# A change to a kernel

A Trainium2 kernel in raw Bass. Each change is traced through the code before it is run; then its result is given, and at the end why.

## The inputs

From the reference program:

~~~python
D_MODEL = 1024
BATCH = 1
SEQ = 2048
DEPTH = 1
CHUNK = 64
Q_BLOCK = 128
N_MEM = 256
EPS = 1e-6
ROPE_THETA = 500000.0
SB_HEADS = 8
SB_HEAD_DIM = D_MODEL // 16
SB_WIDTH = SB_HEADS * SB_HEAD_DIM
DF_HEADS = 4
DF_QK_DIM = D_MODEL // 32
DF_V_DIM = 2 * DF_QK_DIM
DF_WIDTH = DF_HEADS * DF_V_DIM
DF_ROT_DIMS = DF_QK_DIM // 4
MEM_HEADS = 4
MEM_HEAD_DIM = D_MODEL // 16
MEM_WIDTH = MEM_HEADS * MEM_HEAD_DIM
MIX_WIDTH = SB_WIDTH + DF_WIDTH + MEM_WIDTH
PROJ_SIZES = (SB_WIDTH, SB_WIDTH, SB_WIDTH, SB_WIDTH,
              2 * DF_HEADS * DF_QK_DIM, 2 * DF_HEADS * DF_QK_DIM,
              DF_WIDTH, DF_WIDTH,
              MEM_WIDTH, MEM_WIDTH)
PROJ_WIDTH = sum(PROJ_SIZES)
kernel_name = 'hymba_stickbreak_diffattn_memxattn_block'
_drawn_inputs = setup_inputs
def setup_inputs(seed: int = 0) -> dict:
    key = jax.random.key(seed)
    ks = jax.random.split(key, 12)
    f32 = jnp.float32
    x = jax.random.normal(ks[0], (BATCH, SEQ, D_MODEL), f32)
    mem = jax.random.normal(ks[1], (BATCH, N_MEM, D_MODEL), f32)
    offset = jax.random.randint(ks[2], (BATCH, 1), 0, 4096, dtype=jnp.int32)
    positions = (offset + jnp.arange(SEQ, dtype=jnp.int32)[None, :]).astype(jnp.int32)
    w_in = jax.random.normal(ks[3], (DEPTH, D_MODEL, PROJ_WIDTH), f32) * D_MODEL ** -0.5
    w_mem_kv = jax.random.normal(ks[4], (DEPTH, D_MODEL, 2 * MEM_WIDTH), f32) * D_MODEL ** -0.5
    w_out = jax.random.normal(ks[5], (DEPTH, MIX_WIDTH, D_MODEL), f32) * MIX_WIDTH ** -0.5
    g_pre = 1.0 + 0.02 * jax.random.normal(ks[6], (DEPTH, D_MODEL), f32)
    g_post = 1.0 + 0.02 * jax.random.normal(ks[7], (DEPTH, D_MODEL), f32)
    g_mem = 1.0 + 0.02 * jax.random.normal(ks[8], (DEPTH, D_MODEL), f32)
    g_subln = 1.0 + 0.02 * jax.random.normal(ks[9], (DEPTH, DF_V_DIM), f32)
    df_lambda = 0.1 * jax.random.normal(ks[10], (DEPTH, 4, DF_QK_DIM), f32)
    return {'x': x, 'mem': mem, 'positions': positions, 'w_in': w_in, 'w_mem_kv': w_mem_kv,
            'w_out': w_out, 'g_pre': g_pre, 'g_post': g_post, 'g_mem': g_mem,
            'g_subln': g_subln, 'df_lambda': df_lambda}
def setup_inputs(seed=0):
    import zlib
    import numpy as np
    out = dict(_drawn_inputs(seed))
    spreads = {}
    factors = {'g_post': 4.056, 'g_mem': 8.0, 'g_subln': 5.688, 'df_lambda': 4.744}
    for name, (base, spread) in spreads.items():
        noise = np.random.default_rng([zlib.crc32(name.encode()), seed]).standard_normal(out[name].shape)
        drawn = base * np.exp(spread * noise) if base else spread * noise
        out[name] = __import__('jax').numpy.asarray(drawn.astype(out[name].dtype))
    for name, factor in factors.items():
        out[name] = (out[name] * factor).astype(out[name].dtype)
    return out
~~~

## The kernel

This version passes the check below. Parts that the changes do not touch are left out, as marked.

~~~python
from contextlib import ExitStack
import math
import numpy as np
import concourse.bass as bass
from concourse import mybir
F32 = mybir.dt.float32
F32R = mybir.dt.float32r
BF16 = mybir.dt.bfloat16
I32 = mybir.dt.int32
ACT = mybir.ActivationFunctionType
ALU = mybir.AluOpType
AXX = mybir.AxisListType.X
P = 128
D = 1024
S = 2048
DC = D // P
SB = S // P
TQ = 512
NT = S // TQ
NMEM = 256
EPS = 1e-6
HD = 64
SB_H, DF_H, M_H = 8, 4, 4
DQ = 32
V_W = (SB_H + DF_H) * HD
WIDE, NARROW = 256, 128
N_V, N_G = V_W // WIDE, D // WIDE
C_SB = N_V + N_G
C_MK = C_SB + SB_H
C_X = C_MK + 4
# ... lines 31 to 34 left out
SB_STEPS = [(t, kb, max(0, kb - 4 * t)) for t in range(NT) for kb in range(4 * t + 4)]
N_ST = len(SB_STEPS)
SB_LAST = {t: max(i for i, s in enumerate(SB_STEPS) if s[0] == t) for t in range(NT)}
Z_BANK = (0, 1, 2, 3, 6)
SB_LEAD = 5
# ... lines 40 to 53 stand in the diff
GROUPS = (4, 4, 3, 3, 3)
GROUP_AT = tuple(sum(GROUPS[:g]) for g in range(len(GROUPS)))
N_GR = len(GROUPS)
# ... lines 57 to 74 left out
def build(nc, x, mem, positions, w_wide, w_narrow, w_out, g_pre, g_post, g_mem, g_subln,
          df_lambda, const_sq, const_col, out):
    ctx = ExitStack()
    with ctx:
        def sb(name, shape, dt, stack=ctx):
            return stack.enter_context(nc.sbuf_tensor(name, shape, dt))
        def sem(name):
            return ctx.enter_context(nc.semaphore(name))
# ... lines 83 to 87 left out
        rot_scr = dram("rot_scr", (2, P, S))
        qk_scr = dram("qk_scr", (DF_H, 2, P, S))
        ident = sb("ident", [P, P], F32)
        negtri = sb("negtri", [P, P], F32R)
        rotperm = sb("rotperm", [P, P], F32)
# ... lines 93 to 98 left out
        qk_scale = sb("qk_scale", [P, 1], F32)
        w_raw = sb("w_raw", [P, DC * WIDE], F32)
# ... lines 101 to 109 left out
        ring = sb("ring", [P, 6, TQ], F32)
        v1 = sb("v1", [P, SB, HD + 1], F32)
        acc = sb("acc", [P, 2, 4, HD], F32)
        ps = ctx.enter_context(nc.psum_tensor("ps", [P, 8, 512], F32))
        with ExitStack() as first:
# ... lines 115 to 126 left out
            with ExitStack() as a:
                sb_s = sb("sb_s", [P, S], F32R, a)
                sb_ma = sb("sb_ma", [P, S], F32R, a)
                sb_mb = sb("sb_mb", [P, S], F32R, a)
                sp_hi = sb("sp_hi", [P, 4, TQ], F32R, a)
            with ExitStack() as a:
# ... lines 133 to 138 stand in the diff
                with ExitStack() as b:
                    qm_hi = sb("qm_hi", [P, S], F32R, b)
                    qm_lo = sb("qm_lo", [P, S], F32R, b)
        with ExitStack() as last:
            wo_hi = sb("wo_hi", [P, DC, D], F32R, last)
            wo_lo = sb("wo_lo", [P, DC, D], F32R, last)
            with ExitStack() as a:
                df_qk = [[sb(f"df_{n}{u}", [P, 2, S], F32R, a) for n in ("q", "k")] for u in range(2)]
                df_q, df_k = ([df_qk[u][n] for u in range(2)] for n in range(2))
# ... lines 148 to 156 left out
        mem_x, mem_h, mem_g = (ring[:, 2 * i:2 * i + 2, :].rearrange("p a b -> p (a b)") for i in range(3))
# ... lines 158 to 163 left out
        def raw(cols, dc):
            return w_raw[:, dc * cols:(dc + 1) * cols]
        spare = w_hl[:, 2 * DC * NARROW:].rearrange("p (a u n) -> p a u n", a=2, u=2)
        hi_tmp, lo_tmp = spare[:, 0], spare[:, 1]
        X_SUM, X_SRC = 4, 5
# ... lines 169 to 174 stand in the diff
            return small[:, 128 + 20 * (s % 3) + k:128 + 20 * (s % 3) + k + n]
        def df_rc(b):
# ... lines 177 to 184 stand in the diff
            return small[:, 8 + 8 * k + 4 * u:8 + 8 * k + 4 * u + n]
        const_in, const_ok = sem("const_in"), sem("const_ok")
        x_in = [sem(f"x_in{u}") for u in range(4)]
        x_sq, x_var, x_ln, x_y0, x_nr, h_rows = (sem(n) for n in ("x_sq", "x_var", "x_ln", "x_y0", "x_nr", "h_rows"))
        ht_ps, ht_hi_ok, ht_lo_ok = sem("ht_ps"), sem("ht_hi_ok"), sem("ht_lo_ok")
        w_raw_in, w_hi_ok, w_lo_ok, w_free = sem("w_raw_in"), sem("w_hi_ok"), sem("w_lo_ok"), sem("w_free")
        vg_ps, vg_ok, vg_e, vg_ch = sem("vg_ps"), sem("vg_ok"), sem("vg_e"), sem("vg_ch")
        vg_out = [sem("vg_out0"), sem("vg_out1")]
        pos_in, trig_ch, trig_val, trig_out = sem("pos_in"), sem("trig_ch"), sem("trig_val"), sem("trig_out")
        sp_ps, sp_act, sp_dve = sem("sp_ps"), sem("sp_act"), sem("sp_dve")
        sb_z, sb_e, sb_ln, sb_sp, sb_hi, sb_lo, sb_cum, sb_w, sb_o, sb_acc, sb_ch = (
            sem("sb_" + n) for n in ("z", "e", "ln", "sp", "hi", "lo", "cum", "w", "o", "acc", "ch"))
        sb_zero = sem("sb_zero")
        sb_v, sb_yout = [sem("sb_v0"), sem("sb_v1")], [sem("sb_yout0"), sem("sb_yout1")]
        mm_in, mm_sq, mm_ch, mm_ln, mm_y0, mm_h, mm_ps, mm_hi, mm_lo, mm_kv, mm_ka, mm_kd = (
            sem("mm_" + n) for n in ("in", "sq", "ch", "ln", "y0", "h", "ps", "hi", "lo", "kv", "ka", "kd"))
        x_pj, m_qhi, m_qlo = sem("x_pj"), sem("m_qhi"), sem("m_qlo")
# ... lines 202 to 209 stand in the diff
        df_z, df_mn, df_b, df_e, df_st, df_kap = (sem("df_" + n) for n in ("z", "mn", "b", "e", "st", "kap"))
        df_p2s, df_a, df_t, df_at_a, df_at_d, df_o = (
            sem("df_" + n) for n in ("p2s", "a", "t", "at_a", "at_d", "o"))
        df_oc, df_ot, df_ob, df_sq, df_ss, df_f, df_var, df_ln, df_y0, df_nr, df_r, df_g, df_yok = (
            sem("df_" + n) for n in ("oc", "ot", "ob", "sq", "ss", "f", "var", "ln", "y0", "nr", "r", "g", "yok"))
        df_pad = [sem("df_pad0"), sem("df_pad1")]
        pool_go = sem("pool_go")
        lam_ch, lam_e = sem("lam_ch"), sem("lam_e")
        wo_in, wo_hi_ok, wo_lo_ok, gpost_in = [sem("wo_in0"), sem("wo_in1")], sem("wo_hi_ok"), sem("wo_lo_ok"), sem("gpost_in")
        o_xr, o_out = ([sem(f"o_{n}{u}") for u in range(2)] for n in ("xr", "out"))
        o_in = [sem(f"o_in{u}") for u in range(4)]
        o_yg, o_tps, o_thi, o_tlo, o_ps, o_sq, o_ch, o_var, o_ln, o_y0, o_nr, o_n, o_fin = (
            sem("o_" + n) for n in ("yg", "tps", "thi", "tlo", "ps", "sq", "ch", "var", "ln", "y0", "nr", "n", "fin"))
# ... lines 223 to 225 left out
        w_raw_n = w_raw[:, 0:DC * NARROW]
        @block.sync
        def _(sp):
# ... lines 229 to 234 left out
            sp.dma_start(lam_in, df_lambda.broadcast_to((P, 4 * DQ))).then_inc(const_in, 16)
# ... lines 236 to 247 left out
            sp.dma_start(w_raw[:], w_wide[0]).then_inc(w_raw_in, 16)
            load_x(3)
            for i in range(1, SB + 7):
                if i + 3 < SB:
                    load_x(i + 3)
                if i == 6:
                    sp.wait_ge(w_lo_ok, DC)
                    sp.dma_start(w_raw[:], w_wide[1]).then_inc(w_raw_in, 16)
# ... lines 256 to 262 left out
            for c in range(1, N_V):
                sp.wait_ge(w_lo_ok, c * DC + DC)
                sp.dma_start(w_raw[:], w_wide[c + 1]).then_inc(w_raw_in, 16)
                for b in range(8):
                    store_v(c, b)
            def store_gates(c):
                for b in range(8):
                    sp.wait_ge(vg_ok, c * 8 + (N_V * 8 + 8 + b + 1))
                    for r in range(2):
                        s = (2 * b + r) * P
                        sp.dma_start(gate_scr[s:s + P, bass.ts(c, WIDE)],
                                     ring[:, b % 2, r * WIDE:(r + 1) * WIDE]).then_inc(vg_out[b % 2], 16)
            with sp.Fori(0, N_G - 1) as c:
                sp.wait_ge(w_lo_ok, c * DC + (N_V + 1) * DC)
                sp.dma_start(w_raw[:], w_wide[c + (N_V + 1)]).then_inc(w_raw_in, 16)
# ... lines 278 to 281 left out
            sp.dma_start(rot_scr[0], turns[:]).then_inc(trig_out, 16)
            sp.dma_start(rot_scr[1], trig[:]).then_inc(trig_out, 16)
# ... lines 284 to 289 left out
            def stick(h, more):
                sp.wait_ge(w_lo_ok, h * DC + (C_SB + 1) * DC)
                sp.dma_start(w_raw_n, w_narrow[h + 1]).then_inc(w_raw_in, 16)
                for t in range(NT):
                    if t == NT - 1 and more:
                        sp.wait_ge(sb_o, h * N_ST + (1 + SB_STEPS.index((NT - 1, 4, 0))))
# ... lines 296 to 308 left out
            sp.wait_ge(mm_h, 1)
            sp.dma_start(mem_x, mem[P:2 * P, :]).then_inc(mm_in, 16)
            for c in range(C_MK, C_X + 1):
# ... lines 312 to 323 stand in the diff
                sp.wait_ge(df_hi, f + 1)
                sp.dma_start(qk_scr[h, 0, :, cols], hi_tmp[:, f % 2, :].bitcast(F32)).then_inc(qk_out[f % 2], 16)
                sp.wait_ge(df_lo, f + 1)
                sp.dma_start(qk_scr[h, 1, :, cols], lo_tmp[:, f % 2, :].bitcast(F32)).then_inc(qk_out[f % 2], 16)
            def load_qk(h):
                u, half = h % 2, S // 2
                for part, dst, row, first in ((0, df_k, 2 * DQ, 0), (0, df_q, 0, half), (1, df_k, 2 * DQ, half), (2, df_q, 0, 0)):
                    cols = slice(first, first + half)
                    for r, hl in enumerate((0, 1, 0) if dst is df_k else (0, 0, 1)):
                        sp.dma_start(dst[u][r * DQ:(r + 1) * DQ, :, cols].bitcast(F32),
                                     qk_scr[h, hl, row:row + 2 * DQ, cols].rearrange("(m p) s -> p m s", m=2)
                                     ).then_inc(df_in[u][part], 16)
# ... lines 336 to 342 stand in the diff
                    sp.wait_ge(w_lo_ok, (C_X + k) * DC)
                    sp.dma_start(w_raw_n, w_narrow[C_X + k - C_SB]).then_inc(w_raw_in, 16)
                i = slot - 3
                if 0 <= i < N_MT:
                    sp.wait_ge(m_y, i + 1)
                    c0, qb = (SB_H + DF_H + 2 * (i // SB)) * HD, i % SB
                    sp.dma_start(y_scr[qb * P:(qb + 1) * P, c0:c0 + 2 * HD].rearrange("p (a d) -> p a d", a=2),
                                 acc[:, i % 2, 0:2, :]).then_inc(m_yout[i % 2], 16)
# ... lines 351 to 365 stand in the diff
                if k >= 2:
                    sp.wait_ge(wo_lo_ok, k - 1)
                sp.dma_start(w_raw[:, (k % 2) * D:(k % 2 + 1) * D], w_out[k * P:(k + 1) * P, :]).then_inc(wo_in[k % 2], 16)
            def load_y(i):
                row, first = OUT_ROWS[i], (DF_H - 1) * SB // 4
                if i == 0:
                    for q in range(2):
                        sp.wait_ge(sb_yout[q], 1 + 16 * SB_H * NT // 2)
                        sp.wait_ge(m_yout[q], 16 * N_MT // 2)
# ... lines 375 to 427 left out
        def _(pe):
# ... lines 429 to 437 left out
            def first_chunk(t):
# ... lines 439 to 442 left out
                dst = ps[:, 4 + b % 4, r * WIDE:(r + 1) * WIDE]
# ... lines 444 to 459 left out
            with pe.Fori(1, N_V + N_G) as c:
                for b in range(8):
                    pe.wait_ge(vg_ok, c * 8 + (b + 1))
                    for r in range(2):
                        s = (2 * b + r) * P
                        dst = ps[:, b, r * WIDE:(r + 1) * WIDE]
# ... lines 466 to 474 left out
            def project(c, n, bank, done, part=None):
                for dc in range(DC) if part is None else range(2 * part, 2 * part + 2):
                    if n == 0:
                        pe.wait_ge(w_lo_ok, c * DC + (dc + 1))
                    cols = slice(n * TQ, (n + 1) * TQ)
                    pe.matmul(ps[:, bank, :], w_hi(NARROW, dc), ht_hi[:, dc, cols], start=(dc == 0), stop=False)
                    pe.matmul(ps[:, bank, :], w_hi(NARROW, dc), ht_lo[:, dc, cols], start=False, stop=False)
                    mm = pe.matmul(ps[:, bank, :], w_lo(NARROW, dc), ht_hi[:, dc, cols], start=False, stop=(dc == DC - 1))
                    if n == NT - 1 and dc < DC - 1:
                        mm.then_inc(w_free, 1)
                if part in (None, 3):
                    mm.then_inc(done, 1)
# ... lines 487 to 558 left out
            for k in range(4):
                if k >= 2:
                    pe.wait_ge(mm_ka, k - 1)
                    pe.wait_ge(mm_kd, 2)
                for dc in range(DC):
                    pe.wait_ge(w_lo_ok, (C_MK + k) * DC + dc + 1)
                    for b in range(2 if k >= 2 else 1):
                        first, end = dc == 0, dc == DC - 1
                        if k < 2:
                            dst, rows = ps[:, 2 + k, 0:NMEM], slice(0, NMEM)
                            pe.matmul(dst, w_hi(NARROW, dc), mt_hi[:, dc, rows], start=first, stop=False)
                            pe.matmul(dst, w_hi(NARROW, dc), mt_lo[:, dc, rows], start=False, stop=False)
                            mm = pe.matmul(dst, w_lo(NARROW, dc), mt_hi[:, dc, rows], start=False, stop=end)
                        else:
                            dst, rows = ps[:, 2 * k + b, 0:P], slice(b * P, (b + 1) * P)
                            pe.matmul(dst, mt_hi[:, dc, rows], w_hi(NARROW, dc), start=first, stop=False)
                            pe.matmul(dst, mt_hi[:, dc, rows], w_lo(NARROW, dc), start=False, stop=False)
                            mm = pe.matmul(dst, mt_lo[:, dc, rows], w_hi(NARROW, dc), start=False, stop=end)
                    if dc < DC - 1:
# ... lines 578 to 594 stand in the diff
            for i in range(N_MT + 2):
                if i < N_MT:
                    p, qb = i // SB, i % SB
# ... lines 598 to 603 stand in the diff
                        pe.matmul(dst, qm_hi[half, cols], km_hi[half, p, :], start=True, stop=False)
                        pe.matmul(dst, qm_hi[half, cols], km_lo[half, p, :], start=False, stop=False)
                        mm = pe.matmul(dst, qm_lo[half, cols], km_hi[half, p, :], start=False, stop=True)
# ... lines 607 to 625 stand in the diff
                for e in X_AT[i - 1]:
                    if e in X_D:
                        x_exchange(X_D.index(e))
                for e in X_AT[i]:
                    x_project(e)
            def df_scores(s, j):
                if s >= N_SL:
                    return
# ... lines 634 to 639 stand in the diff
                    part = (0, 1, 4).index(j)
                    pe.wait_ge(df_in[u][part], (96, 48, 48)[part] * (s // 16 + 1))
                if U >= 3:
                    pe.wait_ge(df_e, U - 2)
                for g in range(-(-keys // TQ)):
                    w = min(TQ, keys - g * TQ)
                    mm = pe.matmul(ps[:, 2 * (j % 3) + g, 0:w], df_q[u][:, m, row * P:(row + 1) * P],
                                   df_k[u][:, m, first + g * TQ:first + g * TQ + w], start=True, stop=True)
# ... lines 648 to 722 left out
            def out_products(i):
                u = i % 2
                pe.wait_ge(o_tlo, 2 * i + 2)
                for g in range(2):
                    if i >= 2:
                        pe.wait_ge(o_n, 2 * (i - 2) + g + 1)
                    dst, cols = ps[:, 4 + 2 * u + g, :], slice(g * 512, (g + 1) * 512)
# ... lines 730 to 743 left out
        def _(act):
# ... lines 745 to 823 left out
            def sb_log(h, i):
                j0 = SB_STEPS[i % N_ST][2]
                act.wait_ge(sb_e, h * N_ST + (i + 1))
                nc.scalar.activation(ring[:, i % 4, j0 * P:], ring[:, i % 4, j0 * P:], ACT.Ln, bias=1.0).then_inc(sb_ln, 1)
            def sb_exp_w(h, i):
# ... lines 829 to 832 left out
                nc.scalar.activation(ring[:, 4 + i % 2, j0 * P:], ps[:, Z_BANK[i % 5], j0 * P:], ACT.Exp).then_inc(sb_w, 1)
            def sb_stack_hi(h, n, k):
                cols = slice(n % NT * TQ, (n % NT + 1) * TQ)
                act.wait_ge(sp_ps, h * NT + (n + 1))
                dst, src, scale = ((sb_ma[0:HD, cols], ps[0:HD, 7, :], HD ** -0.5), (sb_s[HD:P, cols], ps[HD:P, 7, :], 1.0),
                                   (sb_ma[HD:P, cols], ps[0:HD, 7, :], HD ** -0.5))[k]
                nc.scalar.activation(dst, src, ACT.Copy, scale=scale).then_inc(sp_act, 1)
# ... lines 840 to 865 left out
            for b in range(2):
# ... lines 867 to 871 left out
                if b:
# ... lines 873 to 875 left out
                    nc.scalar.activation(col(3, 1), col(2, 1), ACT.Exp, scale=-0.5).then_inc(mm_y0, 1)
                act.wait_ge(mm_ps, b + 1)
                for g in range(2):
                    nc.scalar.activation(mt_hi[:, 4 * g:4 * g + 4, b * P:(b + 1) * P],
                                         ps[:, g, :].rearrange("p (c s) -> p c s", c=4), ACT.Copy).then_inc(mm_hi, 1)
            for k in range(4):
                for dc in range(DC):
                    split_hi(C_MK + k + 1, NARROW, dc, (mm_kv, k + 1))
                act.wait_ge(mm_kv, k + 1)
                if k < 2:
                    nc.scalar.activation(km_hi[:, k, :], ps[:, 2 + k, 0:NMEM], ACT.Copy).then_inc(mm_ka, 1)
                else:
                    nc.scalar.activation(vm[:, :, (k - 2) * P:(k - 1) * P], ps[:, 2 * k:2 * k + 2, 0:P], ACT.Copy).then_inc(mm_ka, 1)
            def x_move(e):
                kind, k, n = X_ITEMS[e]
                act.wait_ge(x_pj, e + 1)
# ... lines 892 to 905 stand in the diff
                    act.wait_ge(qk_out[f % 2], 32 * (f // 2))
                nc.scalar.activation(hi_tmp[:, f % 2, :], ring[:, X_SUM, :], ACT.Copy).then_inc(df_hi, 1)
            for e in X_AT[-1]:
                x_move(e)
            for i in range(N_MT + 3):
                if i < N_MT:
                    act.wait_ge(m_nm, i + 1)
                    act.wait_ge(m_t, max(0, i - 1))
                    act.wait_ge(m_y, max(0, i - 3))
                    for a in range(2):
                        e = nc.scalar.activation(ring[:, i % 2, a * NMEM:(a + 1) * NMEM], ps[:, 2 * (i % 2) + a, 0:NMEM],
                                                 ACT.Exp, bias=m_col(1, i)[:, a:a + 1], accum_out=m_col(2, i)[:, a:a + 1])
                    e.then_inc(m_p, 1)
                if 1 <= i <= N_MT:
# ... lines 920 to 934 stand in the diff
                row, at0, first, keys, m = df_units(s)[j]
                if s >= 3 and j == 0:
                    act.wait_ge(df_t, (s - 2) * N_GR)
# ... lines 938 to 944 left out
                dst = (p2 if m else p1)[:, s % (3 - m), at0:at0 + keys]
                bias, total = df_stat(s, (4 if j < 4 else 6) + m), df_stat(s, (8, 10, 8, 10, 14, 14)[j] + m)
                nc.scalar.activation(dst, df_ps(j)[:, 0:keys], ACT.Exp, bias=bias, scale=-1.0, accum_out=total).then_inc(df_e, 1)
            def df_weigh(s, part):
# ... lines 949 to 954 left out
                nc.scalar.activation(x, x, ACT.Copy, scale=df_stat(s, (18, 18, 19)[part])).then_inc(df_p2s, 1)
            def df_evac(s, g):
# ... lines 957 to 963 left out
                nc.scalar.activation(at[:, G % 3, 0:w], ps[:, 6, 0:w], ACT.Copy).then_inc(df_at_a, 1)
            def df_take(s):
# ... lines 966 to 971 left out
                nc.scalar.activation(ots[:], ps[0:HD, 7, :], ACT.Copy).then_inc(df_oc, 1)
# ... lines 973 to 979 left out
                nc.scalar.activation(osq[:], osb[:, b % 2], ACT.Square).then_inc(df_sq, 1)
            def df_root(s):
                if s % 2 or not 0 <= s < N_SL:
# ... lines 983 to 988 stand in the diff
                df_exp(s, 0)
                df_exp(s, 1)
# ... lines 991 to 1001 left out
                if s in WO_SLOT:
                    k = WO_SLOT[s]
                    act.wait_ge(wo_in[k % 2], 16 * (k // 2 + 1))
                    nc.scalar.activation(wo_hi[:, k, :], w_raw[:, (k % 2) * D:(k % 2 + 1) * D], ACT.Copy).then_inc(wo_hi_ok, 1)
            def out_hi(i):
# ... lines 1007 to 1010 left out
                for g in range(2):
                    nc.scalar.activation(yt_hi[:, u, 4 * g:4 * g + 4, :],
                                         ps[:, 2 * u + g, :].rearrange("p (c s) -> p c s", c=4), ACT.Copy).then_inc(o_thi, 1)
# ... lines 1014 to 1030 left out
        def _(dve):
            def split_lo(c, cols, dc):
                dve.wait_ge(w_hi_ok, c * DC + (dc + 1))
                nc.vector.tensor_tensor(w_lo(cols, dc), raw(cols, dc), w_hi(cols, dc).bitcast(F32), ALU.subtract).then_inc(w_lo_ok, 1)
            def newton(var, y0, tmp, y, chain, n):
                nc.vector.tensor_tensor(tmp, y0, y0, ALU.mult).then_inc(chain, 1)
                dve.wait_ge(chain, n + 1)
                nc.vector.tensor_tensor(tmp, tmp, var, ALU.mult).then_inc(chain, 1)
                dve.wait_ge(chain, n + 2)
                nc.vector.tensor_scalar(tmp, tmp, -0.5, 1.5, ALU.mult, ALU.add).then_inc(chain, 1)
                dve.wait_ge(chain, n + 3)
                nc.vector.tensor_tensor(y, tmp, y0, ALU.mult).then_inc(chain, 1)
                dve.wait_ge(chain, n + 4)
            dve.wait_ge(const_in, 80)
            for k, dst in enumerate((ident, negtri, rotperm, ident_b, sb_mask, df_mask_qk)):
                src = (0, 1, 2, 0, 3, 4)[k]
                nc.vector.tensor_copy(dst[:], cst[:, src, :]).then_inc(const_ok, 1)
            nc.vector.memset(v1[:, :, HD:HD + 1], 1.0).then_inc(lam_ch, 1)
            nc.vector.memset(qk_scale[0:2 * DQ, :], -DQ ** -0.5).then_inc(df_scale, 1)
            nc.vector.memset(qk_scale[2 * DQ:P, :], 1.0).then_inc(df_scale, 1)
# ... lines 1051 to 1138 left out
            def sb_add(h, i):
# ... lines 1140 to 1148 left out
                nc.vector.scalar_tensor_tensor(out=a, in0=o[:, :, HD:HD + 1].broadcast_to((P, 4 - j0, HD)), scalar=-1.0, in1=a,
                                               op0=ALU.add, op1=ALU.mult).then_inc(sb_ch, 1)
                dve.wait_ge(sb_ch, h * len(SB_MULS) + (5 + SB_MULS.index(i)))
                nc.vector.tensor_tensor(a, o[:, :, 0:HD], a, ALU.subtract).then_inc(sb_acc, 1)
            def sb_stack_lo(h, n, k):
                cols = slice(n % NT * TQ, (n % NT + 1) * TQ)
                dve.wait_ge(sp_act, h * 12 + (3 * n + 3))
                if k == 0:
                    nc.vector.scalar_tensor_tensor(out=sb_mb[HD:P, cols], in0=ps[0:HD, 7, :], scalar=HD ** -0.5,
                                                   in1=sb_ma[0:HD, cols].bitcast(F32), op0=ALU.mult, op1=ALU.subtract).then_inc(sp_dve, 1)
# ... lines 1159 to 1183 left out
            for b in range(2):
                dve.wait_ge(mm_sq, b + 1)
                nc.vector.tensor_scalar(col(1, b), col(0, b), 1.0 / D, EPS, ALU.mult, ALU.add).then_inc(mm_ch, 1)
                dve.wait_ge(mm_y0, b + 1)
                newton(col(1, b), col(3, b), col(4, b), col(5, b), mm_ch, 5 * b + 1)
                nc.vector.scalar_tensor_tensor(out=mem_h, in0=mem_x, scalar=col(5, b), in1=mem_g,
                                               op0=ALU.mult, op1=ALU.mult).then_inc(mm_h, 1)
# ... lines 1191 to 1195 left out
            for k in range(4):
                for dc in range(DC):
                    split_lo(C_MK + k + 1, NARROW, dc)
                if k < 2:
                    dve.wait_ge(mm_ka, k + 1)
                    nc.vector.tensor_tensor(km_lo[:, k, :], ps[:, 2 + k, 0:NMEM], km_hi[:, k, :].bitcast(F32), ALU.subtract).then_inc(mm_kd, 1)
            def x_lo(e):
                _, k, n = X_ITEMS[e]
# ... lines 1204 to 1222 stand in the diff
                x_lo(e)
            for i in range(N_MT + 3):
                if i < N_MT:
                    dve.wait_ge(m_s, i + 1)
                    nc.vector.tensor_reduce(m_col(0, i), ps[:, 2 * (i % 2):2 * (i % 2) + 2, 0:NMEM], AXX, ALU.max).then_inc(m_mx, 1)
                    dve.wait_ge(m_mx, i + 1)
                    dve.wait_ge(m_p, max(0, i - 3))
                    nc.vector.tensor_scalar(m_col(1, i), m_col(0, i), -1.0, None, ALU.mult).then_inc(m_nm, 1)
                if 2 <= i < N_MT + 2:
                    k = i - 2
                    dve.wait_ge(m_o, k + 1)
                    if k >= 2:
                        dve.wait_ge(m_yout[k % 2], 16 * (k // 2))
# ... lines 1236 to 1254 stand in the diff
                row, _, first, keys, m = df_units(s)[j]
                if s >= 3 and j == 0:
                    dve.wait_ge(df_p2s, 3 * (s - 2))
# ... lines 1258 to 1263 left out
            def df_stats(s):
# ... lines 1265 to 1276 left out
                nc.vector.scalar_tensor_tensor(out=df_stat(s, 18, 2), in0=df_stat(s, 16, 2), scalar=lam, in1=d[:, :, 0],
                                               op0=ALU.mult, op1=ALU.mult).then_inc(df_kap, 1)
# ... lines 1279 to 1295 left out
            def df_variance(s):
# ... lines 1297 to 1303 left out
                nc.vector.tensor_tensor(r2, df_rc(b), df_rc(b), ALU.mult).then_inc(df_g, 1)
                dve.wait_ge(df_ss, b + 1)
                dve.wait_ge(df_g, 2 * b + 1)
                nc.vector.tensor_tensor(ss, ss, r2, ALU.mult).then_inc(df_g, 1)
                dve.wait_ge(df_g, 2 * b + 2)
                nc.vector.tensor_scalar(var, ss, 1.0 / HD, EPS, ALU.mult, ALU.add).then_inc(df_var, 1)
            def df_norm(s):
# ... lines 1311 to 1316 left out
                nc.vector.tensor_tensor(f, df_tmp(20, 4), df_rc(b), ALU.mult).then_inc(df_f, 1)
                dve.wait_ge(df_f, b + 1)
                if b >= 2:
                    dve.wait_ge(df_yout[b % 2], 64 * (b // 2))
                a = acc[:, b % 2]
# ... lines 1322 to 1330 stand in the diff
                df_min(s, 0)
                df_min(s, 1)
                df_stats(s - 1)
# ... lines 1334 to 1342 left out
                if s in (2, 3):
                    nc.vector.memset(df_qk[1][s - 2][3 * DQ:P, :, :].bitcast(F32), 0.0).then_inc(df_pad[1], 1)
                if s - 1 in WO_SLOT:
                    k = WO_SLOT[s - 1]
                    dve.wait_ge(wo_hi_ok, k + 1)
                    nc.vector.tensor_tensor(wo_lo[:, k, :], w_raw[:, (k % 2) * D:(k % 2 + 1) * D], wo_hi[:, k, :].bitcast(F32),
                                            ALU.subtract).then_inc(wo_lo_ok, 1)
            def out_gate(i):
                dve.wait_ge(o_in[i % 4], 32 * (i // 4 + 1))
                nc.vector.tensor_tensor(yb[:, i % 4, :], yb[:, i % 4, :], gb[:, i % 4, :], ALU.mult).then_inc(o_yg, 1)
# ... lines 1353 to 1358 left out
            def out_norm(i):
# ... lines 1360 to 1363 left out
                nc.vector.tensor_scalar(col(2, u), col(5, u), 1.0 / D, EPS, ALU.mult, ALU.add).then_inc(o_var, 1)
                dve.wait_ge(o_y0, i + 1)
                newton(col(2, u), col(4, u), col(5, u), small[:, 4 + u:5 + u], o_nr, 4 * i)
                for g in range(2):
                    cols = slice(g * 512, (g + 1) * 512)
                    nc.vector.scalar_tensor_tensor(out=ob[:, u, cols], in0=ps[:, 4 + 2 * u + g, :], scalar=small[:, 4 + u:5 + u],
                                                   in1=gpost_b[:, cols], op0=ALU.mult, op1=ALU.mult).then_inc(o_n, 1)
# ... lines 1371 to 1385 left out
        def _(pool):
            with pool.Fori(0, SB_H) as h:
                for i in range(N_ST):
# ... lines 1389 to 1391 left out
                    nc.gpsimd.tensor_tensor(ring_r[:, i % 4, j0 * P:], ring[:, i % 4, j0 * P:],
                                            sp_hi[:, i % 4, j0 * P:].bitcast(F32), ALU.subtract).then_inc(sb_lo, 1)
            for f in range(len(X_D)):
                pool.wait_ge(df_hi, f + 1)
                if f >= 2:
                    pool.wait_ge(qk_out[f % 2], 32 * (f // 2))
# ... lines 1398 to 1403 stand in the diff
                    pool.wait_ge(df_p2s, 3 * s + k + 1)
                    a = p1[:, s % 3, first:end]
                    pool.sem_inc(pool_go, 1)
# ... lines 1407 to 1458 left out
~~~

## The check

Each version is built for the chip and then run in the instruction-level simulator with its race detector on. The run must end, and the outputs must be finite and agree with the reference within bounds. A version can fail by a data race, a semaphore race, a deadlock, NaN or inf, wrong values, a read of memory that it has not written, or a refusal by the build. The simulator fills memory that was never written with NaN and refuses most reads of bytes that still belong to an earlier tile.

## Change 1, to the kernel above

~~~diff
--- before.py
+++ after.py
@@ -40,14 +40,15 @@
 SB_PROJECT = ((0, 2, 5), (0, 3, 14), (1, 0, 28), (1, 1, 36))
 SB_SPLIT = 20
 SB_MULS = [i for i, s in enumerate(SB_STEPS) if s[1] > 0]
-X_ITEMS = ([("m", 0, n) for n in range(NT)] + [("d", 0, n) for n in range(NT)] + [("m", 1, n) for n in range(NT)]
-           + [("d", h, n) for h in (1, 2, 3) for n in range(NT)])
+X_ITEMS = [(kind, k, n) for kind, k in (("m", 0), ("d", 0), ("d", 1), ("m", 1), ("d", 2), ("d", 3)) for n in range(NT)]
 N_X = len(X_ITEMS) // NT
-X_SLOT = (-1, -1, 1, 2, 4, 5, 7, 8, 11, 12, 13, 16, 18, 19, 20, 21, 23, 24, 25, 26, 28, 29, 30, 31)
+X_SLOT = (-1, -1, 0, 1, 3, 4, 5, 6, 7, 8, 9, 10, 12, 13, 14, 15, 17, 18, 19, 20, 22, 23, 24, 25)
+X_BANK = (7, 5)
+X_PAIRED = 6
 X_AT = {s: [e for e in range(len(X_ITEMS)) if X_SLOT[e] == s] for s in range(-3, 40)}
 X_D = [e for e, item in enumerate(X_ITEMS) if item[0] == "d"]
 X_M = [e for e, item in enumerate(X_ITEMS) if item[0] == "m"]
-X_SPLIT = {X_SLOT[NT * k + NT - 1] + 1: k + 1 for k in range(N_X - 1)}
+X_SPLIT = {X_SLOT[NT * k + NT - 1]: k + 1 for k in range(N_X - 1)}
 N_MT = (M_H // 2) * SB
 N_SL = DF_H * SB // 2
 UNITS = 6
@@ -133,6 +134,7 @@
                 km_hi = sb("km_hi", [P, 2, NMEM], F32R, a)
                 km_lo = sb("km_lo", [P, 2, NMEM], F32R, a)
                 vm = sb("vm", [P, 2, M_H * HD], F32, a)
+                cs_odd = sb("cs_odd", [P, 2, TQ], F32, a)
                 with ExitStack() as b:
                     mt_hi = sb("mt_hi", [P, DC, NMEM], F32R, b)
                     mt_lo = sb("mt_lo", [P, DC, NMEM], F32R, b)
@@ -169,6 +171,8 @@
         psf = ps[:].rearrange("p b n -> p (b n)")
         def m_col(k, i):
             return small[:, 8 + 8 * k + 2 * (i % 4):10 + 8 * k + 2 * (i % 4)]
+        def m_values(k):
+            return ps[:, 2 * ((k + 1) % 2), NMEM:NMEM + 2 * HD]
         def df_ps(j):
             return psf[:, (j % 3) * KEYS:(j % 3 + 1) * KEYS]
         def df_stat(s, k, n=1):
@@ -177,8 +181,7 @@
             return small[:, 192 + 4 * (b % 3):196 + 4 * (b % 3)]
         def df_tmp(k, n):
             return small[:, 208 + k:208 + k + n]
-        cos_c = w_raw[:, DC * NARROW:DC * NARROW + TQ]
-        sin_c = w_raw[:, DC * NARROW + TQ:DC * NARROW + 2 * TQ]
+        cos_sin = (w_raw[:, DC * NARROW:].rearrange("p (a n) -> p a n", a=2), cs_odd)
         def norm_col(k, t):
             return small[:, 8 + 8 * k + 2 * (t % 4):9 + 8 * k + 2 * (t % 4)]
         def col(k, u, n=1):
@@ -202,8 +205,9 @@
         m_s, m_mx, m_nm, m_p, m_t, m_pt, m_o, m_rc, m_y = (
             sem("m_" + n) for n in ("s", "mx", "nm", "p", "t", "pt", "o", "rc", "y"))
         m_yout = [sem("m_yout0"), sem("m_yout1")]
-        df_cs, df_x, df_px, df_t1, df_t2, df_x2, df_hi, df_lo, df_scale = (
-            sem("df_" + n) for n in ("cs", "x", "px", "t1", "t2", "x2", "hi", "lo", "scale"))
+        df_x, df_px, df_t1, df_t2, df_x2, df_hi, df_lo, df_scale = (
+            sem("df_" + n) for n in ("x", "px", "t1", "t2", "x2", "hi", "lo", "scale"))
+        df_cs = [sem("df_cs0"), sem("df_cs1")]
         qk_out = [sem("qk_out0"), sem("qk_out1")]
         df_v, df_yout = ([sem(f"df_{n}{u}") for u in range(2)] for n in ("v", "yout"))
         df_in = [[sem(f"df_in{u}_{part}") for part in range(3)] for u in range(2)]
@@ -312,12 +316,12 @@
                 sp.wait_ge(w_lo_ok, (c + 1) * DC)
                 sp.dma_start(w_raw_n, w_narrow[c + 1 - C_SB]).then_inc(w_raw_in, 16)
             def load_cos_sin(f):
-                if f:
-                    sp.wait_ge(df_t1, f)
-                    sp.wait_ge(df_t2, f)
+                if f >= 2:
+                    sp.wait_ge(df_t1, f - 1)
+                    sp.wait_ge(df_t2, f - 1)
                 n = X_ITEMS[X_D[f]][2]
-                for q, dst in enumerate((cos_c, sin_c)):
-                    sp.dma_start(dst, rot_scr[q, :, n * TQ:(n + 1) * TQ]).then_inc(df_cs, 16)
+                for q in range(2):
+                    sp.dma_start(cos_sin[f % 2][:, q, :], rot_scr[q, :, n * TQ:(n + 1) * TQ]).then_inc(df_cs[f % 2], 16)
             def store_qk(f):
                 _, h, n = X_ITEMS[X_D[f]]
                 cols = slice(n * TQ, (n + 1) * TQ)
@@ -336,7 +340,8 @@
             def load_df_v(h):
                 dst = v2[:] if h % 2 else v1[:, :, 0:HD]
                 sp.dma_start(dst, v_rows[h + SB_H]).then_inc(df_v[h % 2], 16)
-            load_cos_sin(0)
+            for f in range(2):
+                load_cos_sin(f)
             for slot in range(N_MT + 4):
                 if slot - 1 in X_SPLIT and X_SPLIT[slot - 1] + 1 < N_X:
                     k = X_SPLIT[slot - 1] + 1
@@ -351,15 +356,18 @@
                 for e in X_AT[slot - 2]:
                     if e in X_D:
                         f = X_D.index(e)
-                        if f + 1 < len(X_D):
-                            load_cos_sin(f + 1)
+                        if f + 2 < len(X_D):
+                            load_cos_sin(f + 2)
                         store_qk(f)
+                if slot == X_SLOT[-1] + 3:
+                    for u in range(2):
+                        sp.wait_ge(qk_out[u], 32 * NT // 2)
+                    sp.wait_ge(x_pj, len(X_ITEMS))
+                    load_qk(0)
+                    load_df_v(0)
             for u in range(2):
                 sp.wait_ge(qk_out[u], 32 * len(X_D) // 2)
-            sp.wait_ge(x_pj, len(X_ITEMS))
             sp.wait_ge(m_y, N_MT)
-            load_qk(0)
-            load_df_v(0)
             load_df_v(1)
             load_qk(1)
             def load_wo(k):
@@ -578,17 +586,18 @@
                         mm.then_inc(w_free, 1)
                 mm.then_inc(mm_kv, 1)
             def x_project(e):
-                kind, k, n = X_ITEMS[e]
-                if e:
-                    before = sum(x < e for x in X_D)
-                    if e - 1 in X_D:
-                        pe.wait_ge(df_t2, before)
+                if e >= 2:
+                    differential = sum(x <= e - 2 for x in X_D)
+                    if e - 2 in X_D:
+                        pe.wait_ge(df_x, differential)
                     else:
-                        pe.wait_ge(m_qlo, e - before)
-                project(C_X + e // NT, n, 7, x_pj)
+                        pe.wait_ge(m_qlo, e - 1 - differential)
+                project(C_X + e // NT, X_ITEMS[e][2], X_BANK[e % 2], x_pj)
             def x_exchange(f):
+                pe.wait_ge(df_t2, f)
                 pe.wait_ge(df_x, f + 1)
-                pe.matmul(ps[:, 7, :], rotperm[:], ring[:, X_SRC, :], start=True, stop=True).then_inc(df_px, 1)
+                pe.matmul(ps[:, X_PAIRED, :], rotperm[:], ring[:, X_SRC, :], start=True, stop=True).then_inc(df_px, 1)
+            pe.wait_ge(mm_kd, 2)
             pe.wait_ge(mm_ka, 4)
             for e in X_AT[-1]:
                 x_project(e)
@@ -598,6 +607,7 @@
                     if qb % 4 == 0:
                         pe.wait_ge(m_qlo, i // 4 + 1)
                     pe.wait_ge(m_p, max(0, i - 1))
+                    pe.wait_ge(m_y, max(0, i - 2))
                     cols = slice(qb * P, (qb + 1) * P)
                     for a in range(2):
                         dst, half = ps[:, 2 * (i % 2) + a, 0:NMEM], slice(a * HD, (a + 1) * HD)
@@ -607,19 +617,19 @@
                     mm.then_inc(m_s, 1)
                 if 1 <= i <= N_MT:
                     k = i - 1
-                    pe.wait_ge(m_pt, max(0, k - 1))
+                    pe.wait_ge(m_pt, k)
                     pe.wait_ge(m_p, k + 1)
                     for ab in range(4):
-                        mm = pe.transpose(ps[:, 4 + k % 2, ab * P:(ab + 1) * P], ring[:, k % 2, ab * P:(ab + 1) * P], ident[:])
+                        mm = pe.transpose(ps[:, 4, ab * P:(ab + 1) * P], ring[:, k % 2, ab * P:(ab + 1) * P], ident[:])
                     mm.then_inc(m_t, 1)
                 if i >= 2:
                     k = i - 2
                     p = k // SB
-                    pe.wait_ge(m_y, k)
+                    pe.wait_ge(m_y, max(0, k - 1))
                     pe.wait_ge(m_pt, k + 1)
                     for a in range(2):
                         for b in range(2):
-                            mm = pe.matmul(ps[:, 6, a * HD:(a + 1) * HD],
+                            mm = pe.matmul(m_values(k)[:, a * HD:(a + 1) * HD],
                                            ring[:, 2 + k % 2, (2 * a + b) * P:(2 * a + b + 1) * P],
                                            vm[:, b, (2 * p + a) * HD:(2 * p + a + 1) * HD], start=(b == 0), stop=(b == 1))
                     mm.then_inc(m_o, 1)
@@ -634,6 +644,9 @@
                 row, _, first, keys, m = df_units(s)[j]
                 u = df_pair(s)[0] % 2
                 U = s * UNITS + j
+                if s == 0 and j == 0:
+                    pe.wait_ge(m_y, N_MT)
+                    pe.wait_ge(df_x2, len(X_D))
                 if s in (0, 8) and j == 0:
                     pe.wait_ge(df_pad[u], 2)
                 if s % 8 == 0 and j in (0, 1, 4):
@@ -892,14 +905,14 @@
                 if kind == "m":
                     if k:
                         act.wait_ge(m_s, 4 * n + 4)
-                    nc.scalar.activation(qm_hi[:, n * TQ:(n + 1) * TQ], ps[:, 7, :], ACT.Copy, scale=HD ** -0.5).then_inc(m_qhi, 1)
+                    nc.scalar.activation(qm_hi[:, n * TQ:(n + 1) * TQ], ps[:, X_BANK[e % 2], :], ACT.Copy, scale=HD ** -0.5).then_inc(m_qhi, 1)
                     return
                 f = X_D.index(e)
                 if f == 0:
                     act.wait_ge(df_scale, 2)
                 if f:
                     act.wait_ge(df_x2, f)
-                nc.scalar.activation(ring[:, X_SRC, :], ps[:, 7, :], ACT.Copy, scale=qk_scale[:]).then_inc(df_x, 1)
+                nc.scalar.activation(ring[:, X_SRC, :], ps[:, X_BANK[e % 2], :], ACT.Copy, scale=qk_scale[:]).then_inc(df_x, 1)
             def x_hi(f):
                 act.wait_ge(df_x2, f + 1)
                 if f >= 2:
@@ -920,15 +933,15 @@
                     k = i - 1
                     act.wait_ge(m_t, k + 1)
                     act.wait_ge(m_o, max(0, k - 1))
-                    nc.scalar.activation(ring[:, 2 + k % 2, :], ps[:, 4 + k % 2, :], ACT.Copy).then_inc(m_pt, 1)
+                    nc.scalar.activation(ring[:, 2 + k % 2, :], ps[:, 4, :], ACT.Copy).then_inc(m_pt, 1)
                 for e in X_AT[i - 1] if i else []:
                     if e in X_D:
                         x_hi(X_D.index(e))
-                for e in X_AT[i]:
-                    x_move(e)
                 if i in X_SPLIT:
                     for dc in range(DC):
                         split_hi(C_X + X_SPLIT[i], NARROW, dc, (x_pj, NT * X_SPLIT[i]))
+                for e in X_AT[i]:
+                    x_move(e)
             def df_exp(s, j):
                 if s >= N_SL:
                     return
@@ -983,6 +996,8 @@
                     return
                 rsqrt_of(df_tmp(4, 4), df_tmp(8, 4), df_tmp(12, 4), df_var, s // 2 + 1, df_ln, df_y0)
             act.wait_ge(m_y, N_MT)
+            for u in range(2):
+                act.wait_ge(qk_out[u], 32 * len(X_D) // 2)
             for s in range(N_SL + 6):
                 df_evac(s - 2, 0)
                 df_take(s - 4)
@@ -1204,19 +1219,19 @@
                 g = k * NT + n
                 cols = slice(n * TQ, (n + 1) * TQ)
                 dve.wait_ge(m_qhi, g + 1)
-                nc.vector.scalar_tensor_tensor(out=qm_lo[:, cols], in0=ps[:, 7, :], scalar=HD ** -0.5,
+                nc.vector.scalar_tensor_tensor(out=qm_lo[:, cols], in0=ps[:, X_BANK[e % 2], :], scalar=HD ** -0.5,
                                                in1=qm_hi[:, cols].bitcast(F32), op0=ALU.mult, op1=ALU.subtract).then_inc(m_qlo, 1)
             def x_cosine(f):
                 dve.wait_ge(df_x, f + 1)
-                dve.wait_ge(df_cs, 32 * (f + 1))
+                dve.wait_ge(df_cs[f % 2], 32 * (f // 2 + 1))
                 if f:
                     dve.wait_ge(df_hi, f)
                     dve.wait_ge(df_lo, f)
-                nc.vector.tensor_tensor(ring[:, X_SUM, :], ring[:, X_SRC, :], cos_c, ALU.mult).then_inc(df_t1, 1)
+                nc.vector.tensor_tensor(ring[:, X_SUM, :], ring[:, X_SRC, :], cos_sin[f % 2][:, 0, :], ALU.mult).then_inc(df_t1, 1)
             def x_rotate(f):
                 dve.wait_ge(df_px, f + 1)
                 dve.wait_ge(df_t1, f + 1)
-                nc.vector.tensor_tensor(ring[:, X_SRC, :], ps[:, 7, :], sin_c, ALU.mult).then_inc(df_t2, 1)
+                nc.vector.tensor_tensor(ring[:, X_SRC, :], ps[:, X_PAIRED, :], cos_sin[f % 2][:, 1, :], ALU.mult).then_inc(df_t2, 1)
                 dve.wait_ge(df_t2, f + 1)
                 nc.vector.tensor_tensor(ring[:, X_SUM, :], ring[:, X_SUM, :], ring[:, X_SRC, :], ALU.add).then_inc(df_x2, 1)
             for e in X_AT[-1]:
@@ -1236,19 +1251,19 @@
                     nc.vector.reciprocal(m_col(3, k), m_col(2, k)).then_inc(m_rc, 1)
                     dve.wait_ge(m_rc, k + 1)
                     nc.vector.tensor_tensor(acc[:, k % 2, 0:2, :],
-                                            ps[:, 6, 0:2 * HD].rearrange("p (a d) -> p a d", a=2),
+                                            m_values(k).rearrange("p (a d) -> p a d", a=2),
                                             m_col(3, k).unsqueeze(2).broadcast_to((P, 2, HD)), ALU.mult).then_inc(m_y, 1)
                 for e in X_AT[i - 1] if i else []:
                     if e in X_D:
                         x_rotate(X_D.index(e))
+                if i in X_SPLIT:
+                    for dc in range(DC):
+                        split_lo(C_X + X_SPLIT[i], NARROW, dc)
                 for e in X_AT[i]:
                     if e in X_D:
                         x_cosine(X_D.index(e))
                     else:
                         x_lo(e)
-                if i in X_SPLIT:
-                    for dc in range(DC):
-                        split_lo(C_X + X_SPLIT[i], NARROW, dc)
             def df_min(s, j):
                 if s >= N_SL:
                     return
@@ -1322,9 +1337,6 @@
                 nc.vector.tensor_tensor(a, osb[:, b % 2], f.unsqueeze(2).broadcast_to((P, 4, HD)), ALU.mult).then_inc(df_r, 1)
                 dve.wait_ge(df_r, b + 1)
                 nc.vector.tensor_tensor(a, a, gsub_b.unsqueeze(1).broadcast_to((P, 4, HD)), ALU.mult).then_inc(df_yok, 1)
-            dve.wait_ge(x_pj, len(X_ITEMS))
-            for x in df_qk[0]:
-                nc.vector.memset(x[3 * DQ:P, :, :].bitcast(F32), 0.0).then_inc(df_pad[0], 1)
             for q in range(2):
                 dve.wait_ge(m_yout[q], 16 * N_MT // 2)
             for s in range(N_SL + 6):
@@ -1398,6 +1410,11 @@
                 pool.sem_inc(pool_go, 1)
                 nc.gpsimd.tensor_tensor(lo_tmp[:, f % 2, :], ring[:, X_SUM, :], hi_tmp[:, f % 2, :].bitcast(F32),
                                         ALU.subtract).then_inc(df_lo, 1)
+            pool.wait_ge(df_lo, len(X_D))
+            pool.wait_ge(x_pj, len(X_ITEMS))
+            for x in df_qk[0]:
+                nc.gpsimd.memset(x[3 * DQ:P, :, :].bitcast(F32), 0.0).then_inc(df_pad[0], 1)
+            pool.wait_ge(df_pad[0], 2)
             for s in range(N_SL):
                 h, big, small = df_pair(s)
                 for k, (first, end) in enumerate(((0, KEYS), (KEYS, (big + 1) * P), ((big + 1) * P, PAIR))):
~~~

### Trace

1. Hunks in order.
 - Constants: `X_ITEMS` becomes m0, d0, d1, m1, d2, d3. `X_SLOT` is tighter, `X_SPLIT` is one slot earlier, and `X_BANK`/`X_PAIRED` are new.
 - `cs_odd`: 4 KiB per partition, ahead of `mt_*`/`qm_*`.
 - `m_values(k)`: values move from bank 6 to columns 256:384 of a score bank.
 - `cos_sin` pair, with `df_cs` as two semaphores.
 - SP: two-deep cosine loads; `load_qk(0)`/`load_df_v(0)` move to slot 28.
 - PE: projections alternate banks 7/5, exchange uses bank 6, transposes bank 4 only. `df_scores` gains two waits.
 - ACT/DVE: new banks, split before move, added `qk_out` waits.
 - The DVE memset of `df_qk[0]` moves to Pool.

2. Tables. There are 24 items, and `X_SLOT` is -1,-1,0,1 | 3-6 | 7-10 | 12-15 | 17-20 | 22-25. `X_SPLIT` = {1:1, 6:2, 10:3, 15:4, 20:5}. `project(C_X + e // NT, ...)` takes its group by position, so group 2 must now hold d1 in `w_narrow`. The packing is not printed, and whether it follows `X_ITEMS` cannot be seen. Printed lines neither show nor exclude a mismatch.

3. Space. The stick phase holds `sb_s`, `sb_ma`, `sb_mb`, `sp_hi` at 8 KiB each, 32 KiB. The second branch was 6+16 = 22 KiB and becomes 26. The peak is unchanged.

4. Do shifted buffers hit live data? `cs_odd` sits at 6-10 KiB, on `sb_s`/`sb_ma`. `load_cos_sin(1)` has no wait of its own, but SP has just passed `sp.wait_ge(w_lo_ok, (c + 1) * DC)` for c = C_X. That split follows `split_hi(..., (mm_kv, k + 1))`, which is behind PE's memory matmuls and so behind the stick matmuls; the Trainium skill's TensorE page has matmuls complete in program order. `mt_lo` (18-26) newly reaches `sp_hi` at 24-26, which Pool also reads. PE's cumulative products should need Pool's `sb_lo`, though those lines are left out; `mm_hi` comes after `mm_ps`, later on PE. No printed line contradicts the order.

5. Cosine pair. The `w_raw` slice is 2048-1024 = 1024 columns, so 2x512. Load f ≥ 2 waits `df_t1`, `df_t2` ≥ f-1, which is exactly the completion of user f-2. `df_cs[f % 2]` ≥ 32*(f//2+1): f=0→32, f=2→64, f=15→256. The next increments on a semaphore start only after its prior user finished. One in-flight pair per semaphore; closed.

6. Projection banks. e=2 waits `m_qlo` ≥ 1; e=4 ≥ 3; e=6 (e-2=4, differential) `df_x` ≥ 1; e=12 `df_x` ≥ 7; e=14 `m_qlo` ≥ 14-1-8 = 5; e=23 `df_x` ≥ 14. Each names the item two back, whose bank is reused. For a differential item only ACT reads the projection bank, so `df_x` suffices. Initially banks 5 and 7 were read by ACT for `vm`; `pe.wait_ge(mm_ka, 4)` covers them.

7. Exchange in bank 6: `pe.wait_ge(df_t2, f)` covers DVE's read of exchange f-1. `X_SRC` is rewritten by `x_move` only after `df_x2` ≥ f. Fine.

8. Do values in a score bank collide? At PE trip i, scores go to banks 2*(i%2) and +1, and values k=i-2 to bank 2*((i-1)%2), where scores i-1 lived. Before that, transpose k=i-1 waits `m_p` ≥ i, so exp(i-1) and the preceding reduce have finished. Trip 5: scores in banks 2,3; values 3 in bank 0, after `m_p` ≥ 5. Trip 6 scores return to bank 0 after `m_y` ≥ 4, so DVE has read values 3. Last, trip 33: values 31 in bank 0, where values 29 are done by `m_y` ≥ 30.

9. Accumulation bits. The PSUM page says a starting matmul clears the whole bank's bits on the quadrants it writes. The a=0 pair completes before a=1 starts, and scores there were already consumed. The next scores start afresh. No open group is cut.

10. Bank 4 alone: transpose k waits `m_pt` ≥ k, so copy k-1 has read it. ACT's copy k-1 is in its trip k, PE's transpose k in trip k+1; no circle.

11. Split before move, trip 6. PE: scores 6, transposes 5, values 4, exchange f=2, project e=7 (`df_x` ≥ 2). ACT: exp, `m_pt`, `x_hi(2)`, split 2 waiting `x_pj` 8, then `x_move(7)`. DVE: `x_rotate(2)`, `split_lo`, `x_cosine(3)`. Does project 7 need ACT's later move? No, only e=5. At trip 15 the split waits `x_pj` 16, and project 15 needs `m_qlo` of e=13. At trip 1, `x_pj` 4 needs e=1's `m_qlo`. All precede.

12. Weight loads: SP slot 2 loads group 2, slots 7, 11, 16 load 3, 4, 5; slot 21 gives k=6 and is skipped. Each waits for the previous `split_lo`, and each split comes slots later. Project 8 at PE trip 7 needs split 2 from trip 6. Consistent.

13. Two-ahead loads against consecutive items: item at slot t, f; `load_cos_sin(f)` is issued at SP slot t after f-2's rotate (DVE trip t-1), and is needed by `x_cosine` in DVE trip t. SP slot t also stores y index t-3, made in DVE trip t-1. `x_hi(f)` needs store f-2, also slot t, in ACT trip t+1. No cycle.

14. `qm` reuse: e=12..15 wait `m_s` 4..16; e=15 runs at PE trip 15, after scores 15 are issued. Scores 16 wait `m_qlo` 5 = e=12. Good.

15. Early `load_qk(0)` at slot 28. The last store, e=23, is issued at slot 27. `qk_out[u]` ≥ 64 is f=0,2 or 1,3. Could later stores meet it? Store f=4 needs `df_hi` 5, and `x_hi(4)` itself waited for 64; so no. `x_pj` 24 frees the ht buffers. `df_qk[0]` lies 64-96 KiB into the last stack, after the 64 KiB of `wo_*`; the start of the first stack is left out, and two ht buffers of 64 KiB would span that range. `load_df_v(0)` writes `v1`, finished with the stick heads.

16. The moved memset: Pool waits `df_lo` 16 and `x_pj` 24, then clears partitions 96-127, disjoint from the DMA's rows 0-95. SBUF only, legal on Pool; PE still waits `df_pad[u]` ≥ 2.

17. Removed waits. SP formerly gated differential work through late loads. Now PE waits `m_y` N_MT and `df_x2` 16 before writing banks 0-5, which covers DVE's values and ACT's bank 5 read; ACT waits both `qk_out` at 256 = 8*32. SP still waits `m_y` before `load_qk(1)`. `w_raw` upper half is free by then, since all stores follow all rotations.

18. Weighing: banks, counts and trip orders close. The riskiest new access is the values product beside scores, closed by `pe.wait_ge(m_p, k + 1)` and `pe.wait_ge(m_y, max(0, i - 2))`. What stays open is the unseen packing and overlay layout. The forecast is a pass, with wrong values from the reordered groups the main alternative.

Verdict before the run: it passes the check (chance of passing: 77 in 100).

### Result

The version passed the check. It also gave the right result on a Trainium2 chip.

## Why change 1 passed

A near version failed with a data race:

~~~text
PsumBankConflict: PSUM bank conflict (core 0): PE WRITE(ps) and the earlier DVE READ(ps) both use PSUM bank 0, partitions 0-31, and nothing orders them: the earlier instruction is DVE instruction #1959 and engine PE is only synchronized with DVE instructions through #1957.
Prior Instruction I-13505 : DVE TensorTensor wait:S[m_rc]>=30 out=[dt.float32@acc_set+256:[[512, 128], [1, 128]]] in=[dt.float32@ps_set+256:[[4096, 128], [1, 128]], dt.float32@small_set+34:[[256, 128], [1, 2], [0, 64]]] op=AluOpType.mult  update:S[m_y]++1
[cut]
~~~

From that version to this one:

~~~diff
--- before.py
+++ after.py
@@ -626,4 +626,5 @@
                     k = i - 2
                     p = k // SB
+                    pe.wait_ge(m_y, max(0, k - 1))
                     pe.wait_ge(m_pt, k + 1)
                     for a in range(2):
~~~

The easiest place to break is the values product's new home. `m_values(k)` puts it in columns 256:384 of a score bank, so consecutive uses of one bank are two tiles apart and DVE must finish `m_y` for k-2 first. The line that keeps this is `pe.wait_ge(m_y, max(0, k - 1))`.

During score trips it is redundant: `pe.wait_ge(m_y, max(0, i - 2))` asks for k, which is more. With `N_MT` = 32 the last score trip is 31 and asks for 29. Trip 32 writes values 30 to bank 2, where the previous values were values 28, so 29 is enough; the reads of scores 31 there are covered by `pe.wait_ge(m_p, k + 1)`. Trip 33 has no score wait, and values 31 goes to bank 0, last read for values 29. That needs 30, which only k-1 = 30 gives.

The near version lacks just this line. Its message names the DVE read with `S[m_rc]>=30` at `ps_set+256`, which is values 29 in bank 0. Synchronization through #1957 likely comes by way of `m_p`, from the `m_nm` instruction of tile 31. The PE write is likely values 31.

The deciding rule comes from the message and the PSUM page: PE and DVE accesses to one bank and quadrant must be ordered. Before the change, bank 6 was guarded by `pe.wait_ge(m_y, k)`.

The trace in hindsight. Step 8 decided it: its last trip, "values 31 in bank 0, where values 29 are done by `m_y` ≥ 30", recounts correctly, though the line giving 30 is not quoted.

Step 18 is false where it says the access is "closed by `pe.wait_ge(m_p, k + 1)` and `pe.wait_ge(m_y, max(0, i - 2))`". The near version has both and raced. They leave `m_y` at 29 for trip 33; `pe.wait_ge(m_y, max(0, k - 1))` supplies 30.

The pass settles, for this run, step 2's unseen packing and the overlay doubts of steps 4 and 15, all of which rested on left-out lines.

To carry over. When a product moves into a bank shared with a pipelined stage, check the drain trips after that stage's loop condition turns false: a wait inside the skipped branch no longer protects the bank's last reuse.
